# A change to a kernel

A Trainium2 kernel in raw Bass for eight cores. Each change is traced through the code before it is run; then its result is given, and at the end why.

## The inputs

From the reference program:

~~~python
D_MODEL = 1024
BATCH = 16
SEQ = 2048
DEPTH = 1
CHUNK = 64
Q_BLOCK = 128
MIX_WIDTH = D_MODEL
LRU_WIDTH = MIX_WIDTH // 2
LRU_BLOCKS = 8
LRU_BLOCK_DIM = LRU_WIDTH // LRU_BLOCKS
LRU_CONV = 4
LRU_C = 8.0
DIFF_WIDTH = MIX_WIDTH - LRU_WIDTH
DIFF_HEADS = 4
DIFF_VDIM = DIFF_WIDTH // DIFF_HEADS
DIFF_QK = DIFF_VDIM // 2
REL_BUCKETS = 32
REL_MAX_DIST = 128
FFN_MULT = 3
D_FF = FFN_MULT * D_MODEL
FFN_CONV = 3
EPS = 1e-6
SUBLN_EPS = 1e-5
NEG_INF = -1e30
IN_COLS = 2 * LRU_WIDTH + 2 * DIFF_WIDTH + DIFF_WIDTH
kernel_name = "hymba_rglru_diffattn_convffn"
def setup_inputs(seed: int = 0) -> dict:
    key = jax.random.key(seed)
    ks = jax.random.split(key, 24)
    f32 = jnp.float32
    nrm = lambda k, shape, sc: jax.random.normal(k, shape, f32) * sc
    a_c = jax.random.uniform(ks[8], (DEPTH, LRU_WIDTH), f32, 0.9, 0.999)
    a = a_c ** (1.0 / LRU_C)
    lru_lambda = jnp.log(a) - jnp.log1p(-a)
    return {
        "x": nrm(ks[0], (BATCH, SEQ, D_MODEL), 1.0),
        "norm1_g": 1.0 + nrm(ks[1], (DEPTH, D_MODEL), 0.02),
        "w_in": nrm(ks[2], (DEPTH, D_MODEL, IN_COLS), D_MODEL ** -0.5),
        "lru_conv_w": nrm(ks[3], (DEPTH, LRU_CONV, LRU_WIDTH), LRU_CONV ** -0.5),
        "lru_conv_b": nrm(ks[4], (DEPTH, LRU_WIDTH), 0.01),
        "lru_wa": nrm(ks[5], (DEPTH, LRU_BLOCKS, LRU_BLOCK_DIM, LRU_BLOCK_DIM), LRU_BLOCK_DIM ** -0.5),
        "lru_ba": nrm(ks[6], (DEPTH, LRU_BLOCKS, LRU_BLOCK_DIM), 0.01),
        "lru_wx": nrm(ks[7], (DEPTH, LRU_BLOCKS, LRU_BLOCK_DIM, LRU_BLOCK_DIM), LRU_BLOCK_DIM ** -0.5),
        "lru_bx": nrm(ks[9], (DEPTH, LRU_BLOCKS, LRU_BLOCK_DIM), 0.01),
        "lru_lambda": lru_lambda,
        "diff_lq1": nrm(ks[10], (DEPTH, DIFF_QK), 0.1),
        "diff_lk1": nrm(ks[11], (DEPTH, DIFF_QK), 0.1),
        "diff_lq2": nrm(ks[12], (DEPTH, DIFF_QK), 0.1),
        "diff_lk2": nrm(ks[13], (DEPTH, DIFF_QK), 0.1),
        "diff_subln_g": 1.0 + nrm(ks[14], (DEPTH, DIFF_VDIM), 0.02),
        "rel_bias": nrm(ks[15], (REL_BUCKETS, DIFF_HEADS), 0.5),
        "w_out": nrm(ks[16], (DEPTH, MIX_WIDTH, D_MODEL), MIX_WIDTH ** -0.5),
        "norm2_g": 1.0 + nrm(ks[17], (DEPTH, D_MODEL), 0.02),
        "ffn_w_up": nrm(ks[18], (DEPTH, D_MODEL, 2 * D_FF), D_MODEL ** -0.5),
        "ffn_conv_w": nrm(ks[19], (DEPTH, FFN_CONV, D_FF), FFN_CONV ** -0.5),
        "ffn_conv_b": nrm(ks[20], (DEPTH, D_FF), 0.01),
        "ffn_w_down": nrm(ks[21], (DEPTH, D_FF, D_MODEL), D_FF ** -0.5),
        "final_norm_g": 1.0 + nrm(ks[22], (D_MODEL,), 0.02),
    }
~~~

## The kernel

This version passes the check below. Parts that the changes do not touch are left out, as marked.

~~~python
import math
from contextlib import ExitStack
import numpy as np
import concourse.bass as bass
import concourse.mybir as mybir
from concourse.bass_utils import run_bass_kernel_spmd
F32 = mybir.dt.float32
BF16 = mybir.dt.bfloat16
AF = mybir.ActivationFunctionType
ALU = mybir.AluOpType
AX = mybir.AxisListType
NCORES = 8
D = 1024
G = 512
LAMBDA_INIT = 0.8 - 0.6 * math.exp(-0.3 * 0)
EPS = 1e-6
SUBLN_EPS = 1e-5
NRING = 3
KVS = 4
SLACK = 2.0
TW = 516
class Buf:
    __slots__ = ("name", "w", "r")
    def __init__(self, name):
        self.name = name
        self.w = None
        self.r = {}
class Sched:
    NDS = 52
    def __init__(self, nc, stack):
        self.nc = nc
        self.eng = {"pe": nc.tensor, "act": nc.scalar, "dve": nc.vector, "pool": nc.gpsimd, "sp": nc.sync}
        self.prog = {k: [] for k in self.eng}
        self.sems = {}
        for k in ["pe", "act", "dve", "pool"]:
            self.sems[("e", k)] = stack.enter_context(nc.semaphore("s_" + k))
        for i in range(self.NDS):
            self.sems[("d", i)] = stack.enter_context(nc.semaphore("d%d" % i))
        self.ecount = {k: 0 for k in self.eng}
        self.dcount = [0] * self.NDS
        self.dpool = {"sp": list(range(0, 24)), "pool": list(range(24, 52))}
        self.dnext = {"sp": 0, "pool": 0}
        self.waited = {k: {} for k in self.eng}
        self.free_at = {k: 0.0 for k in self.eng}
        self.done_at = {}
        self.wire = {"sp": 0.0, "pool": 0.0}
        self.func_set = None
    def _need(self, eng, reads, writes):
        need = {}
        def add(s, v):
            if need.get(s, 0) < v:
                need[s] = v
        for b in reads:
            if b.w is not None:
                add(*b.w)
        for b in writes:
            if b.w is not None:
                add(*b.w)
            for s, v in b.r.items():
                add(s, v)
        if eng == "pe":
            need.pop(("e", "pe"), None)
        return need
    def _deps(self, eng, need):
        out = []
        for s, v in need.items():
            if self.waited[eng].get(s, 0) >= v:
                continue
            self.waited[eng][s] = v
            out.append((s, v))
        return out
    def _update(self, reads, writes, tok):
        s, v = tok
        for b in reads:
            if b.r.get(s, 0) < v:
                b.r[s] = v
        for b in writes:
            b.w = tok
            b.r = {}
    def start_of(self, eng, reads, writes):
        t = self.free_at[eng]
        for s, v in self._need(eng, reads, writes).items():
            d = self.done_at[(s, v)] + (0.06 if s == ("e", eng) else 0.15)
            if d > t:
                t = d
        return t
    def op(self, eng, fn, reads=(), writes=(), dur=0.5, gap=0.0):
        t = self.start_of(eng, reads, writes)
        waits = self._deps(eng, self._need(eng, reads, writes))
        self.ecount[eng] += 1
        tok = (("e", eng), self.ecount[eng])
        self.prog[eng].append((fn, waits, tok[0], 1))
        self._update(reads, writes, tok)
        self.free_at[eng] = t + dur
        self.done_at[tok] = t + dur + gap
        return tok
    def dma(self, q, out, in_, reads=(), writes=(), nbytes=0, rate=None, **kw):
        rate = rate or (300e3 if q == "sp" else 220e3)
        t = self.start_of(q, reads, writes)
        waits = self._deps(q, self._need(q, reads, writes))
        pool_ = self.dpool[q]
        i = pool_[self.dnext[q] % len(pool_)]
        self.dnext[q] += 1
        s = ("d", i)
        prev = self.dcount[i]
        if prev and self.waited[q].get(s, 0) < prev:
            self.waited[q][s] = prev
            waits.append((s, prev))
            t = max(t, self.done_at[(s, prev)])
        self.dcount[i] += 16
        tok = (s, self.dcount[i])
        self.prog[q].append((lambda e: e.dma_start(out=out, in_=in_, **kw), waits, s, 16))
        self._update(reads, writes, tok)
        self.free_at[q] = t + 0.1
        o = "pool" if q == "sp" else "sp"
        t0 = max(self.wire[q], t)
        dt = nbytes / rate
        share = min(dt, max(0.0, self.wire[o] - t0))
        self.wire[q] = t0 + dt + share
        self.done_at[tok] = self.wire[q] + 4.0
        return tok
    def wait_all(self, eng, toks):
        waits = []
        for s, v in toks:
            if self.waited[eng].get(s, 0) < v:
                self.waited[eng][s] = v
                waits.append((s, v))
        self.prog[eng].append((None, waits, None, 0))
    def emit(self, block):
        def mk(k):
            def body(e):
                for fn, waits, sem, inc in self.prog[k]:
                    for s, v in waits:
                        e.wait_ge(self.sems[s], v)
                    if fn is not None:
                        ins = fn(e)
                        ins.then_inc(self.sems[sem], inc)
            return body
        block.tensor(mk("pe"))
        block.scalar(mk("act"))
        block.vector(mk("dve"))
        block.gpsimd(mk("pool"))
        block.sync(mk("sp"))
class Chain:
    __slots__ = ("gen", "prio", "seq", "req")
    def __init__(self, gen, prio, seq):
        self.gen = gen
        self.prio = prio
        self.seq = seq
        self.req = next(gen, None)
class Flow:
    def __init__(self, sched, pools):
        self.s = sched
        self.pools = {k: list(range(n)) for k, n in pools.items()}
        self.marks = set()
        self.live = []
        self.n = 0
        self.mode = "exp"
    def go(self, gen, prio):
        self.n += 1
        c = Chain(gen, prio, self.n)
        if c.req is not None:
            self.live.append(c)
            self.live.sort(key=lambda c: (c.prio, c.seq))
    def _step(self, c, value=None):
        try:
            c.req = c.gen.send(value)
        except StopIteration:
            c.req = None
            self.live.remove(c)
    def _settle(self):
        moved = True
        while moved:
            moved = False
            for c in list(self.live):
                while c.req is not None and c.req[0] not in ("op", "dma"):
                    k = c.req[0]
                    if k == "get":
                        free = self.pools[c.req[1]]
                        if not free:
                            break
                        self._step(c, free.pop(0))
                    elif k == "put":
                        self.pools[c.req[1]].append(c.req[2])
                        self._step(c)
                    elif k == "need":
                        if c.req[1] not in self.marks:
                            break
                        self._step(c)
                    elif k == "mark":
                        self.marks.add(c.req[1])
                        self._step(c)
                    elif k == "go":
                        g, p = c.req[1], c.req[2]
                        self._step(c)
                        self.go(g, p)
                    elif k == "mode":
                        self.mode = c.req[1]
                        self._step(c)
                    moved = True
    def run(self):
        s = self.s
        while self.live:
            self._settle()
            best = None
            for c in self.live:
                r = c.req
                if r[0] == "op":
                    if r[6] is not None and r[6] != self.mode:
                        continue
                    t = s.start_of(r[1], r[4], r[5])
                elif r[0] == "dma":
                    t = s.start_of(r[1], r[4], r[5])
                else:
                    continue
                key = (round(t, 3), c.prio, c.seq)
                if best is None or key < best[0]:
                    best = (key, c)
            if best is None:
                if self.live:
                    raise RuntimeError("stuck: " + " ".join("%s:%s" % (c.req[0], c.req[1]) for c in self.live))
                break
            c = best[1]
            r = c.req
            if r[0] == "op":
                dur = r[2]
                if r[6] is not None and r[6] != s.func_set:
                    s.func_set = r[6]
                    dur += 1.3
                tok = s.op(r[1], r[3], r[4], r[5], dur, r[7])
            else:
                tok = s.dma(r[1], r[2], r[3], r[4], r[5], r[6], **(r[7] if len(r) > 7 else {}))
            self._step(c, tok)
def t_pe(cols, n=1):
    return n * (cols / 2400.0 + 0.0025)
def t_act(cols):
    return 0.19 + cols / 1200.0
def t_dve(cols, rate=1):
    return 0.16 + cols / (880.0 * (1.6 if rate == 2 else 1.0))
def t_pool(cols, two=True):
    return 0.18 + cols * (0.0021 if two else 0.001)
def o_pe(dur, fn, reads, writes):
    return ("op", "pe", dur, fn, reads, writes, None, 0.15)
def o_act(cols, fn, reads, writes, tset=None):
    return ("op", "act", t_act(cols), fn, reads, writes, tset, 0.1)
def o_dve(cols, fn, reads, writes, rate=1):
    return ("op", "dve", t_dve(cols, rate), fn, reads, writes, None, 0.08)
def o_pool(cols, fn, reads, writes, two=True, dur=None):
    return ("op", "pool", t_pool(cols, two) if dur is None else dur, fn, reads, writes, None, 0.05)
class Pack:
    def __init__(self):
        self.cols = []
        self.off = {}
        self.n = 0
    def add(self, name, arr):
        arr = np.ascontiguousarray(arr, dtype=np.float32).reshape(128, -1)
        self.off[name] = (self.n, arr.shape[1])
        self.cols.append(arr)
        self.n += arr.shape[1]
    def build(self):
        return np.ascontiguousarray(np.concatenate(self.cols, axis=1))
def _rel_bucket_np(rel):
    half = 16
    max_exact = 8
    ret = (rel > 0).astype(np.int32) * half
    n = np.abs(rel)
    nf = np.maximum(n, 1).astype(np.float32)
    large = max_exact + (np.log(nf / max_exact) / math.log(128 / max_exact) * (half - max_exact)).astype(np.int32)
    large = np.minimum(large, half - 1)
    return ret + np.where(n < max_exact, n, large)
def _chunkT(v, nchunk):
    return np.asarray(v, np.float32).reshape(nchunk, 128).T
# ... lines 273 to 314 left out
def slab_of(w):
    k = w.shape[0] // 128
    return w.reshape(k, 128, w.shape[1]).transpose(1, 0, 2).reshape(128, -1)
def build(nseq, S, pk_off, npar, st_off, nst):
    NG = S // G
    ngrp = nseq * NG
    NPRE = min(3, ngrp)
    PRE = [("k", 0), ("q", 0), ("v", 0), ("lrux", 0), ("k", 1), ("v", 1), ("gate", 0), ("k", 2), ("v", 2), ("q", 1)]
    nc = bass.Bass("TRN2", target_bir_lowering=False)
    x_d = nc.dram_tensor("x", [ngrp, 128, 8, G], F32, kind="ExternalInput").ap()
    wa_d = nc.dram_tensor("wa", [19, 128, 4096], F32, kind="ExternalInput").ap()
    wd_d = nc.dram_tensor("wd", [8, 128, 3072], F32, kind="ExternalInput").ap()
    par_d = nc.dram_tensor("params", [128, npar], F32, kind="ExternalInput").ap()
    stg_d = nc.dram_tensor("stage", [128, nst], F32, kind="ExternalInput").ap()
    out_d = nc.dram_tensor("out", [ngrp, 128, 8, G], F32, kind="ExternalOutput").ap()
    sa_d = nc.dram_tensor("wa16", [19, 128, 4096], BF16).ap()
    sh_d = nc.dram_tensor("h16", [128, 8 * G], BF16).ap()
    sd_d = nc.dram_tensor("wd16", [8, 128, 3072], BF16).ap()
    with ExitStack() as st:
        S_ = Sched(nc, st)
        T = lambda name, shape, dt: st.enter_context(nc.sbuf_tensor(name, shape, dt))
        NPOOL = {"G": 6, "N": 6, "L": 9, "O": 1}
        prm = T("prm", [128, npar], F32)
        ring = T("ring", [128, NRING, 4096], BF16)
        KT = T("KT", [128, KVS, 4, G], BF16)
        Va = T("Va", [128, KVS * 4, 4, 130], BF16)
        xp = T("xp", [128, 8, 2, G], F32)
        H = T("H", [128, 2, 8, G], BF16)
# ... lines 343 to 347 left out
        PT = T("PT", [128, 3, G], BF16)
        ob = T("ob", [128, 4, 128], BF16)
        bdw = T("bdw", [128, 2, 4, 128], BF16)
        ident = T("ident", [128, 128], BF16)
        ones = T("ones", [128, 128], F32)
        tG = T("tG", [128, NPOOL["G"], TW], F32)
        tN = T("tN", [128, NPOOL["N"], G], F32)
# ... lines 355 to 360 left out
        banks = [st.enter_context(nc.psum_tensor("pb%d" % i, [128, 512], F32)) for i in range(8)]
        block = st.enter_context(nc.Block())
        def pv(name, a=0, b=None):
            o, n = pk_off[name]
            return prm[:, o + a:o + (n if b is None else b)]
        stg = tG[:].rearrange("p a b -> p (a b)")
        def sv(name):
            o, n = st_off[name]
            return stg[:, o:o + n]
        SM = {}
        smn = [0]
        def smalloc(name, n):
            SM[name] = (smn[0], n)
            smn[0] += n
        def smv(name, a=0, b=None):
            o, n = SM[name]
            return sm[:, o + a:o + (n if b is None else b)]
        for name, n in [("lam", 1), ("neglam", 1), ("e1", 1), ("e2", 1), ("s1", 1), ("s2", 1), ("cneg", 4),
                        ("hba", 4), ("hbx", 4), ("cneg2", 4), ("lnhalf", 1), ("dummy", 1), ("subg2", 1), ("half", 1), ("eps", 1), ("seps", 1),
# ... lines 380 to 399 left out
        b_ob = Buf("ob")
        b_bdw, b_ident, b_ones = Buf("bdw"), Buf("ident"), Buf("ones")
        b_G, b_N, b_L, b_O = (nb(k, NPOOL[k]) for k in "GNLO")
        b_sm = {k: Buf("sm_" + k) for k in SM}
        b_lhalo = nb("lhalo", 4)
        b_lstate = nb("lstate", 4)
        b_fhalo = nb("fhalo", 24)
        b_ps = nb("ps", 8)
        b_out = Buf("out")
        DB = (5, 6, 7)
        SB = (0, 1)
        AC = 2
        out_toks = []
        op = S_.op
        SL_IN, SL_OUT, SL_UP = 0, 5, 7
        b_stage = b_G
# ... lines 416 to 420 left out
        nsmall = pk_off["biasT"][0]
        op("pool", lambda e: e.memset(ones[:], 1.0), writes=[b_ones])
        op("pool", lambda e: e.memset(smv("eps"), EPS), writes=[b_sm["eps"]])
        op("pool", lambda e: e.memset(smv("seps"), SUBLN_EPS), writes=[b_sm["seps"]])
# ... lines 425 to 428 left out
        op("act", lambda e: e.activation(out=smv("dummy"), in_=smv("half"), func=AF.Ln), [b_sm["half"]],
           [b_sm["dummy"]], 1.5)
        S_.func_set = "exp"
        t1 = tO[:, 0, 0:128]
        def setup():
            yield need(("pre_dma",))
            yield o_dve(128, lambda e: e.tensor_copy(out=ident[:], in_=sv("ident")), b_stage, [b_ident])
            for k, nm in enumerate(("lru_wa", "lru_wx")):
                yield o_dve(512, lambda e, k=k, nm=nm: e.tensor_copy(
                    out=bdw[:, k, :, :], in_=sv(nm).rearrange("p (c m) -> p c m", c=4)), b_stage, [b_bdw])
            for k, (a, b) in enumerate((("diff_lq1", "diff_lk1"), ("diff_lq2", "diff_lk2"))):
                s_n, e_n = "s%d" % (k + 1), "e%d" % (k + 1)
                yield o_dve(64, lambda e, a=a, b=b: e.tensor_tensor(out=t1[:, 0:64], in0=sv(a), in1=sv(b),
                                                                    op=ALU.mult), b_stage, [b_O[0]])
                yield o_dve(64, lambda e, s_n=s_n: e.tensor_reduce(out=smv(s_n), in_=t1[:, 0:64], axis=AX.X,
                                                                   op=ALU.add), [b_O[0]], [b_sm[s_n]])
                yield o_act(1, lambda e, s_n=s_n, e_n=e_n: e.activation(out=smv(e_n), in_=smv(s_n), func=AF.Exp),
                            [b_sm[s_n]], [b_sm[e_n]], "exp")
            yield o_dve(1, lambda e: e.tensor_tensor(out=smv("lam"), in0=smv("e1"), in1=smv("e2"), op=ALU.subtract),
                        [b_sm["e1"], b_sm["e2"]], [b_sm["lam"]])
            yield o_dve(1, lambda e: e.tensor_scalar(out=smv("neglam"), in0=smv("lam"), scalar1=-1.0,
                                                     scalar2=-LAMBDA_INIT, op0=ALU.mult, op1=ALU.add),
                        [b_sm["lam"]], [b_sm["neglam"]])
            yield o_act(4, lambda e: e.activation(out=smv("tmp4"), in_=pv("llam"), func=AF.Exp, scale=-1.0),
                        [b_prm], [b_sm["tmp4"]], "exp")
            yield o_act(4, lambda e: e.activation(out=smv("tmp4"), in_=smv("tmp4"), func=AF.Ln, bias=1.0, scale=1.0),
                        [b_sm["tmp4"]], [b_sm["tmp4"]], "exp")
            for dst, src, sb, k in (("cneg2", smv("tmp4"), b_sm["tmp4"], -4.0),
                                    ("cneg", smv("tmp4"), b_sm["tmp4"], -8.0),
                                    ("hba", pv("lba"), b_prm, 0.5), ("hbx", pv("lbx"), b_prm, 0.5),
                                    ("subg2", pv("subg"), b_prm, 1.0 - LAMBDA_INIT), ("farn", pv("farb"), b_prm, -1.0)):
                yield o_dve(4, lambda e, dst=dst, src=src, k=k: e.tensor_scalar(out=smv(dst), in0=src, scalar1=k,
                                                                                scalar2=None, op0=ALU.mult),
                            [sb], [b_sm[dst]])
            for h in range(4):
                yield o_act(256, lambda e, h=h: e.activation(out=pv("biasT", h * 256, h * 256 + 256),
                                                             in_=pv("biasT", h * 256, h * 256 + 256),
                                                             func=AF.Identity, bias=smv("farn", h, h + 1), scale=1.0),
                            [b_sm["farn"], b_bias], [b_bias])
            yield mark(("setup",))
        def go(gen, prio):
            return ("go", gen, prio)
        P_T, P_SMALL, P_EV, P_D, P_BG = 0, 1, 2, 3, 5
        def sooner(*ops, slack=0.0):
            end = lambda k: S_.start_of(ops[k][1], ops[k][4], ops[k][5]) + ops[k][2] - (slack if k == len(ops) - 1 else 0)
            return ops[min(range(len(ops)), key=end)]
        def copy_op(out, in_, reads, writes, cols=G, scale=1.0):
            a_ = o_act(cols, lambda e: e.activation(out=out, in_=in_, func=AF.Copy, scale=scale), reads, writes)
            if scale == 1.0:
                d_ = o_dve(cols, lambda e: e.tensor_copy(out=out, in_=in_), reads, writes)
            else:
                d_ = o_dve(cols, lambda e: e.tensor_scalar(out=out, in0=in_, scalar1=scale, scalar2=None, op0=ALU.mult),
                           reads, writes)
            return sooner(a_, d_)
        def first_of(g):
            return g % NG == 0
        def rstd_tail(acc):
            bk = yield get("bank")
            bank = DB[bk]
            yield o_pe(t_pe(4 * G), lambda e: e.matmul(banks[bank][:], lhsT=ones[:], rhs=tN[:, acc, :], start=True,
                                                       stop=True),
                       [b_ones, b_N[acc]], [b_ps[bank]])
            yield put("N", acc)
            return (yield from rstd_of(bk))
        def rstd_of(bk):
            bank = DB[bk]
            rb = yield get("N")
            yield o_act(G, lambda e: e.activation(out=tN[:, rb, :], in_=banks[bank][:], func=AF.Ln, scale=1.0 / D,
                                                  bias=smv("eps")),
                        [b_ps[bank], b_sm["eps"]], [b_N[rb]], "exp")
            yield put("bank", bk)
            yield o_act(G, lambda e: e.activation(out=tN[:, rb, :], in_=tN[:, rb, :], func=AF.Exp, scale=-0.5),
                        [b_N[rb]], [b_N[rb]], "exp")
            return rb
        def square_add(src, b_src, key, i, st_, on_act, add_dve=False):
            sq = yield get("N")
            a_ = o_act(G, lambda e: e.activation(out=tN[:, sq, :], in_=src, func=AF.Square), [b_src], [b_N[sq]])
            p_ = o_pool(G, lambda e: e.tensor_tensor(out=tN[:, sq, :], in0=src, in1=src, op=ALU.mult), [b_src], [b_N[sq]])
            yield a_ if on_act else sooner(a_, p_, slack=SLACK)
            if i:
                yield need((key, "sq", i - 1))
            if i == 0:
                st_["acc"] = sq
            else:
                acc = st_["acc"]
                fn = lambda e: e.tensor_tensor(out=tN[:, acc, :], in0=tN[:, acc, :], in1=tN[:, sq, :], op=ALU.add)
                d_, p_ = (o_(G, fn, [b_N[acc], b_N[sq]], [b_N[acc]]) for o_ in (o_dve, o_pool))
                yield d_ if add_dve else sooner(d_, p_, slack=SLACK)
                yield put("N", sq)
            yield mark((key, "sq", i))
        def scale_chunks(src_of, gname, hd, rb, key):
            for d in range(8):
                src, b_src = src_of(d)
                yield o_dve(G, lambda e, d=d, src=src: e.scalar_tensor_tensor(
                    out=hd[0][:, d, :], in0=src, scalar=pv(gname, d, d + 1), in1=tN[:, rb, :], op0=ALU.mult,
                    op1=ALU.mult), [b_src, b_N[rb], b_prm], [hd[1][d]])
            yield put("N", rb)
            yield mark(key)
        def x_src(tag, g, d):
            sl = xslots[(tag, g)]
            if len(sl) == 8:
                return tL[:, sl[d], 0:G], b_L[sl[d]]
            return xp[:, sl[d // 2], d % 2, :], b_x[sl[d // 2]][d % 2]
        def x_load(tag, g):
            sl = []
            for i in range(4):
                s_ = yield get("x")
                sl.append(s_)
                yield ("dma", "sp", xp[:, s_, :, :], x_d[g, :, 2 * i:2 * i + 2, :], [], b_x[s_], 512 << 10)
            xslots[(tag, g)] = sl
            yield mark((tag, g))
        def stage_load(i, half):
            sb = yield get("st")
            yield ("dma", "sp", xp[:, 4 + 2 * sb:6 + 2 * sb, :, :].rearrange("p a b c -> p (a b c)"),
                   wa_d[i, :, half * 2048:half * 2048 + 2048], [], b_x[4 + 2 * sb] + b_x[5 + 2 * sb], 1 << 20)
            staged[(i, half)] = sb
            yield mark(("st", i, half))
        staged = {}
        def stage_load_l(i):
            sl = []
            for d in range(8):
                sl.append((yield get("L")))
            assert sl == list(range(sl[0], sl[0] + 8))
            for half in range(2):
                a_ = sl[4 * half]
                yield ("dma", "sp", tL[:, a_:a_ + 4, 0:G],
                       wa_d[i, :, half * 2048:half * 2048 + 2048].rearrange("p (a b) -> p a b", a=4), [],
                       b_L[a_:a_ + 4], 1 << 20)
                staged[(i, half)] = sl[4 * half:4 * half + 4]
                yield mark(("st", i, half))
        def x_chain():
            for g in range(1, NPRE):
                yield from x_load("n1", g)
                if g > 1:
                    yield ("go", keep_h(g), P_D)
            yield from x_loader()
        def keep_h(g):
            yield need(("h1e", g))
            yield ("dma", "sp", sh_d, HT[g][0].rearrange("p a b -> p (a b)"), HT[g][1], [b_sh], 1 << 20)
            for kd in ("lrux", "gate", "q"):
                yield need(("u", kd, g - 1, 3))
            yield ("dma", "sp", HT[1][0].rearrange("p a b -> p (a b)"), sh_d, [b_sh], HT[1][1], 1 << 20)
            yield mark(("h1", g))
        def opening():
# ... lines 573 to 584 left out
            for n, (kind, i) in enumerate(slabs):
                if n in fresh and n > 2:
                    for half in range(2):
                        yield from stage_load(i, half)
# ... lines 589 to 594 left out
        def store_slab(m, i):
            yield need(("slab", m))
            r = pre_ring[i]
            yield ("dma", "sp", sa_d[i], rv(r)[:, 0:4096], b_rv(r), [b_sa[i]], 1 << 20)
            yield mark(("stored", i))
        def x_loader():
            for g in range(ngrp):
                if g > 0:
                    yield need(("load_res", g))
                yield from x_load("res", g)
                if NPRE <= g + 2 < ngrp:
                    yield from x_load("n1", g + 2)
        HT = [(H[:, 0], b_H[0]), (H[:, 1], b_H[1]), (aT[:, 0:8, :], b_aT[0:8]), (aT[:, 8:16, :], b_aT[8:16])]
        def h_of(g, early):
            return HT[g] if early or g == 0 else HT[1]
        def norm1(g, tag, early):
            hd = h_of(g, early)
            yield need((tag, g))
            st_ = {}
            key = (tag + "s", g)
            for d in range(8):
                src, b_src = x_src(tag, g, d)
                yield from square_add(src, b_src, key, d, st_, early, g < 2)
            rb = yield from rstd_tail(st_["acc"])
            if not early:
                for kd in ("lrux", "gate", "q"):
                    yield need(("u", kd, g - 1, 3))
# ... lines 622 to 627 left out
        def rv(r):
            return ring[:, r, :] if r < NRING else aT[:, 16:24, :].rearrange("p a b -> p (a b)")
        def b_rv(r):
            return [b_ring[r]] if r < NRING else b_aT[16:24]
        def mm8(bank, r, c, hd):
            def f(e):
                for kk in range(8):
                    last = e.matmul(banks[bank][:], lhsT=rv(r)[:, kk * 512 + c * 128:kk * 512 + (c + 1) * 128],
                                    rhs=hd[0][:, kk, :], start=(kk == 0), stop=(kk == 7))
                return last
            return o_pe(t_pe(G, 8), f, b_rv(r) + hd[1], [b_ps[bank]])
        def mmv(bank, r, t, hd):
            def f(e):
                for kk in range(8):
                    last = e.matmul(banks[bank][:], lhsT=hd[0][:, kk, t * 128:(t + 1) * 128],
                                    rhs=rv(r)[:, kk * 512:(kk + 1) * 512], start=(kk == 0), stop=(kk == 7))
                return last
            return o_pe(t_pe(G, 8), f, b_rv(r) + hd[1], [b_ps[bank]])
        def mmo(bank, r, c):
            def f(e):
                for kk in range(8):
                    last = e.matmul(banks[bank][:], lhsT=rv(r)[:, kk * 512 + c * 128:kk * 512 + (c + 1) * 128],
                                    rhs=mixT[:, kk, :], start=(kk == 0), stop=(kk == 7))
                return last
            return o_pe(t_pe(G, 8), f, b_rv(r) + b_mix, [b_ps[bank]])
        def mmd(bank, r, part):
            def f(e):
                for kk in range(8 * part, 8 * part + 8):
                    last = e.matmul(banks[bank][:], lhsT=rv(r)[:, kk * 128:(kk + 1) * 128], rhs=aT[:, kk, :],
                                    start=(kk == 0), stop=(kk == 23))
                return last
            return o_pe(t_pe(G, 8), f, b_rv(r) + b_aT[8 * part:8 * part + 8], [b_ps[bank]])
        def fin_q(g, h, bk):
            bank = DB[bk]
            if g > 0:
                yield need(("tq", g - 1, h))
            for c in range(2):
                lo, hi = c * 64, c * 64 + 64
                yield copy_op(qz[lo:hi, h, c, :], banks[bank][lo:hi, :], [b_ps[bank]], [b_q[h]], G, 0.125)
            yield put("bank", bk)
            yield mark(("q", g, h))
        def fin_k(g, h, bk):
            bank = DB[bk]
            if g >= KVS:
                yield need(("tq", g - 1, h))
            yield copy_op(KT[:, g % KVS, h, :], banks[bank][:], [b_ps[bank]], [b_K[g % KVS][h]])
            yield put("bank", bk)
            yield mark(("k", g, h))
        def fin_v(g, t, bk):
            bank = DB[bk]
            if g >= KVS:
                yield need(("tpv", g - 1, 3))
            yield copy_op(Va[:, (g % KVS) * 4 + t, :, 0:128], banks[bank][:].rearrange("p (h e) -> p h e", h=4),
                          [b_ps[bank]], [b_V[g % KVS][t]])
            yield put("bank", bk)
            yield mark(("v", g, t))
        def fin_gate(g, c, bk):
            bank = DB[bk]
            if g > 0:
                yield need(("lru", g - 1, c))
            yield o_act(G, lambda e: e.activation(out=gg[:, c, :], in_=banks[bank][:], func=AF.Gelu_apprx_tanh),
                        [b_ps[bank]], [b_gg[c]], "gelu")
            yield put("bank", bk)
            yield mark(("gg", g, c))
        def back_to_exp():
            return o_act(1, lambda e: e.activation(out=smv("dummy"), in_=smv("half"), func=AF.Ln), [b_sm["half"]],
                         [b_sm["dummy"]], "exp")
        def gate_alone(g):
            yield need(("u", "gate", g, 0))
            if g > 0:
                yield need(("lru", g - 1, 3))
            yield ("mode", "gelu")
            for c in range(4):
                yield need(("gg", g, c))
                yield need(("tanh", g, c))
            yield ("mode", "exp")
            yield back_to_exp()
# ... lines 705 to 749 left out
        def lru(g, c, xc):
# ... lines 751 to 762 left out
            for which, hb in ((0, "hba"), (1, "hbx")):
# ... lines 764 to 769 left out
                yield o_pe(t_pe(G), lambda e, which=which, bank=bank: e.matmul(
                    banks[bank][:], lhsT=bdw[:, which, c, :], rhs=xcb[:, lk, :], start=True, stop=True),
                           [b_bdw, b_xcb[lk]], [b_ps[bank]])
                yield o_act(G, lambda e, bank=bank, t_=t_, hb=hb: e.activation(
                    out=tL[:, t_, 0:G], in_=banks[bank][:], func=AF.Tanh, scale=0.5, bias=smv(hb, c, c + 1)),
                            [b_ps[bank], b_sm[hb]], [b_L[t_]], "gelu")
                yield put("bank", bk)
            yield put("lru", lk)
# ... lines 778 to 788 left out
            def a(dst, src, func, extra, **kw):
                return o_act(G, lambda e: e.activation(out=tL[:, dst, 0:G], in_=tL[:, src, 0:G], func=func, **kw),
                             [b_L[src]] + extra, [b_L[dst]], "exp")
# ... lines 792 to 814 left out
        def fin_upg(f, fc, bk):
            bank = DB[bk]
            gb = yield get("G")
            if first_of(f):
                yield o_dve(2, lambda e: e.memset(tG[:, gb, 0:2], 0.0), [], [b_G[gb]])
            else:
                yield o_pool(2, lambda e: e.tensor_copy(out=tG[:, gb, 0:2], in_=fhalo[:, fc, :]), [b_fhalo[fc]],
                             [b_G[gb]], dur=0.45)
            yield o_act(G, lambda e: e.activation(out=tG[:, gb, 2:514], in_=banks[bank][:], func=AF.Copy),
                        [b_ps[bank]], [b_G[gb]])
            w = lambda j: pv("fcw", fc * 3 + j, fc * 3 + j + 1)
            ga = yield get("G")
            yield o_act(G, lambda e: e.activation(out=tG[:, ga, 0:G], in_=banks[bank][:], func=AF.Identity, scale=w(2),
                                                  bias=pv("fcb", fc, fc + 1)), [b_ps[bank], b_prm], [b_G[ga]])
            yield put("bank", bk)
            yield o_pool(2, lambda e: e.tensor_copy(out=fhalo[:, fc, :], in_=tG[:, gb, 512:514]), [b_G[gb]],
# ... lines 831 to 839 left out
        def fin_val(f, fc, bk):
            bank = DB[bk]
            yield need(("gelu", f, fc // 4))
            yield o_dve(G, lambda e: e.tensor_tensor(out=aT[:, fc, :], in0=banks[bank][:], in1=aT[:, fc, :],
                                                     op=ALU.mult), [b_ps[bank], b_aT[fc]], [b_aT[fc]])
            yield put("bank", bk)
            yield mark(("val", f, fc))
        res_state = {}
        def fin_res(kind, f, d, bk):
            bank = DB[bk]
            yield need(("res", f))
            s_, k = xslots[("res", f)][d // 2], d % 2
            xs = xp[:, s_, k, :]
            yield o_dve(G, lambda e: e.tensor_tensor(out=xs, in0=banks[bank][:], in1=xs, op=ALU.add),
                        [b_ps[bank], b_x[s_][k]], [b_x[s_][k]])
            yield put("bank", bk)
            st_ = res_state.setdefault((kind, f), {})
            yield from square_add(xs, b_x[s_][k], (kind, f), d, st_, True, kind == "down" and f == ngrp - 1)
            if d < 7:
                return
# ... lines 860 to 870 left out
            for i in range(4):
# ... lines 872 to 877 left out
                tk = yield ("dma", "sp", out_d[f, :, 2 * i:2 * i + 2, :], xp[:, sl[i], :, :], b_x[sl[i]], [b_out],
                            512 << 10)
                out_toks.append(tk)
                yield put("x", sl[i])
            yield put("N", rb)
        def attention(g, pace):
# ... lines 884 to 892 left out
            for n, (h, j, c) in enumerate(tiles):
                if pace is not None:
                    yield need(("d", pace(n / len(tiles))))
                s_ = yield get("S")
                bank = SB[s_]
                i0 = max(0, j - qt * 4)
                N = (4 - i0) * 128
                slot = (base + j // 4) % KVS
                jj = j % 4
                yield o_pe(t_pe(N), lambda e, bank=bank, N=N, slot=slot, h=h, jj=jj, c=c, i0=i0: e.matmul(
                    banks[bank][:, 0:N], lhsT=KT[:, slot, h, jj * 128:(jj + 1) * 128], rhs=qz[:, h, c, i0 * 128:G],
                    start=True, stop=True), [b_K[slot][h], b_q[h]], [b_ps[bank]])
                if j == nj - 1 and c == 1:
                    yield mark(("tq", g, h))
                yield go(tile(g, n, h, j, c, s_, i0, N, slot, nj, n == len(tiles) - 1), P_T)
        def tile(g, n, h, j, c, s_, i0, N, slot, nj, last_tile):
# ... lines 909 to 917 left out
            if wn:
                bias_ap = pv("biasT", h * 256 + boff, h * 256 + boff + wn)
                yield o_dve(wn, lambda e: e.tensor_tensor(out=banks[bank][:, 0:wn], in0=banks[bank][:, 0:wn],
                                                          in1=bias_ap, op=ALU.add), [b_ps[bank], b_bias], [b_ps[bank]])
            p = yield get("PT")
            yield o_act(N, lambda e: e.activation(out=PT[:, p, 0:N], in_=banks[bank][:, 0:N], func=AF.Exp),
                        [b_ps[bank]], [b_PT[p]], "exp")
            yield put("S", s_)
            if n:
                yield need(("pv", g, n - 1))
            if j == 0 and c == 0 and (g, h) != (0, 0):
                yield need(("acc", g - 1, 3) if h == 0 else ("acc", g, h - 1))
            def f(e):
                for il in range(i0, 4):
                    ab, off = (AC + c, il * 130) if il < 3 else (AC + 2, c * 130)
                    st_flag = j == 0 and (il == 0 or (il == 3 and c == 0))
                    last = e.matmul(banks[ab][:, off:off + 129], lhsT=PT[:, p, (il - i0) * 128:(il - i0 + 1) * 128],
                                    rhs=Va[:, slot * 4 + j % 4, h, 0:129], start=st_flag, stop=(j == qt * 4 + il),
                                    skip_group_check=True)
                return last
            wb = [b_ps[AC + c], b_ps[AC + 2]] if i0 < 3 else [b_ps[AC + 2]]
            yield o_pe(t_pe(129, 4 - i0), f, [b_PT[p], b_V[slot][j % 4]], wb)
            yield put("PT", p)
            yield mark(("pv", g, n))
            if j == nj - 1 and c == 1:
                yield mark(("tpv", g, h))
                yield go(head_norm(g, h), P_SMALL)
        def head_norm(g, h):
            rs3 = smv("rs").rearrange("p (c r) -> p c r", c=2)
            for c in range(2):
                src = banks[AC + c][:, 0:390].rearrange("p (r w) -> p r w", w=130)[:, :, 128:129]
                dst = smv("rs", 4 * c, 4 * c + 3).rearrange("p (r o) -> p r o", o=1)
                yield o_dve(3, lambda e, src=src, dst=dst: e.reciprocal(out=dst, in_=src), [b_ps[AC + c]],
                            [b_sm["rs"]])
            src = banks[AC + 2][:, 0:260].rearrange("p (r w) -> p r w", w=130)[:, :, 128:129]
            yield o_dve(2, lambda e, src=src: e.reciprocal(out=rs3[:, :, 3:4], in_=src), [b_ps[AC + 2]], [b_sm["rs"]])
            yield o_dve(4, lambda e: e.tensor_scalar(out=smv("rs2n"), in0=smv("rs", 4, 8), scalar1=smv("neglam"),
                                                     scalar2=None, op0=ALU.mult), [b_sm["rs"], b_sm["neglam"]],
# ... lines 956 to 958 left out
            yield o_dve(384, lambda e: e.tensor_tensor(
                out=o3[:, 0:3, :], in0=banks[AC][:, 0:390].rearrange("p (r w) -> p r w", w=130)[:, :, 0:128],
                in1=smv("rs", 0, 3).unsqueeze(2).to_broadcast([128, 3, 128]), op=ALU.mult), [b_ps[AC], b_sm["rs"]],
                        [b_O[o]])
            yield o_dve(128, lambda e: e.tensor_scalar(out=o3[:, 3, :], in0=banks[AC + 2][:, 0:128],
                                                       scalar1=smv("rs", 3, 4), scalar2=None, op0=ALU.mult),
                        [b_ps[AC + 2], b_sm["rs"]], [b_O[o]])
            for il in range(4):
                src = banks[AC + 1][:, il * 130:il * 130 + 128] if il < 3 else banks[AC + 2][:, 130:258]
                bb = b_ps[AC + 1] if il < 3 else b_ps[AC + 2]
                yield o_dve(128, lambda e, il=il, src=src: e.scalar_tensor_tensor(
                    out=o3[:, il, :], in0=src, scalar=smv("rs2n", il, il + 1), in1=o3[:, il, :], op0=ALU.mult,
# ... lines 971 to 986 left out
            bk = yield get("bank")
            bank = DB[bk]
            pbf = banks[bank][:].bitcast(BF16)
            def f(e):
                for il in range(4):
                    last = e.transpose(pbf[:, il * 128:(il + 1) * 128], ob[:, il, :], ident[:])
                return last
            yield o_pe(t_pe(128, 4), f, [b_ob, b_ident], [b_ps[bank]])
            yield put("ob", 0)
            if g > 0:
                yield need(("u", "wout", g - 1, 7))
            yield o_act(G, lambda e: e.activation(out=mixT[:, 4 + h, :], in_=pbf[:, 0:G], func=AF.Identity,
                                                  scale=smv("subg2")), [b_ps[bank], b_sm["subg2"]], [b_mix[4 + h]])
            yield put("bank", bk)
            yield mark(("mixa", g, h))
        units = []
        def add(kind, g, idxs):
            for i in idxs:
                units.append((kind, g, i))
        def window(f):
            g = f + 1
# ... lines 1008 to 1029 left out
        def slab_key(u):
            kind, g, i = u
            if kind in ("lrux", "gate", "q", "k", "v"):
                return ("a", SL_IN + ("lrux", "gate", "q", "k", "v").index(kind))
            if kind == "wout":
                return ("a", SL_OUT + i // 4)
            if kind == "upg":
                return ("a", SL_UP + i // 4)
            if kind == "val":
                return ("a", SL_UP + 6 + i // 4)
            return ("d", i)
        slabs = []
        slab_no = []
        for i, u in enumerate(units):
            k = slab_key(u)
            if k in slabs and (i < npre_units or u[0] in ("k", "v") and u[1] < NPRE):
                slab_no.append(slabs.index(k))
                continue
            if not slabs or slab_no[-1] != len(slabs) - 1 or slabs[-1] != k:
                slabs.append(k)
            slab_no.append(len(slabs) - 1)
        slab_end = {n: i for i, n in enumerate(slab_no)}
        pos = {u: i for i, u in enumerate(units)}
        ring_of = {}
        fresh = set()
        seen = set()
        for n, key in enumerate(slabs):
            if key[0] == "a" and key not in seen:
                seen.add(key)
                fresh.add(n)
        n_pre = max(slab_no[:npre_units]) + 1
        pre_ring = {}
        PRE_RING = {0: (0, None), 1: (2, None), 2: (1, None), 3: (3, None), 4: (3, 3)}
        def loader():
            for n, (kind, i) in enumerate(slabs):
                if n in PRE_RING:
                    r, behind = PRE_RING[n]
                    if behind is not None:
                        yield need(("slab_end", behind))
                else:
                    r = yield get("ring")
                if n in fresh:
                    for half in range(2):
# ... lines 1073 to 1078 left out
                        else:
                            src = xp[:, 4 + 2 * sb:6 + 2 * sb, :, :].rearrange("p a b c -> p (a b c)")
                            b_src = b_x[4 + 2 * sb] + b_x[5 + 2 * sb]
                        if n == 0 and half == 1:
                            yield o_act(2048, lambda e, dst=dst, src=src: e.activation(out=dst, in_=src, func=AF.Copy),
                                        b_src, b_rv(r))
# ... lines 1085 to 1096 left out
                    pre_ring[i] = r
                    if n not in (0, 1, 2, 4):
                        yield ("dma", "sp", sa_d[i], rv(r)[:, 0:4096], b_rv(r), [b_sa[i]], 1 << 20)
                    continue
                if kind == "a":
                    yield ("dma", "sp", ring[:, r, :], sa_d[i], [b_sa[i]], [b_ring[r]], 1 << 20)
                elif b_sd[i].w is None:
                    yield ("dma", "pool", ring[:, r, 0:3072], wd_d[i], [], [b_ring[r]], 3 << 19,
                           {"max_dma_last_dim": 4096})
# ... lines 1106 to 1110 left out
        def give_back(n, r):
            yield need(("stored", slabs[n][1]))
            if r < NRING:
                yield put("ring", r)
        def store_down(i, r):
            yield ("dma", "sp", sd_d[i], ring[:, r, 0:3072], [b_ring[r]], [b_sd[i]], 3 << 18)
        FIN = {"q": fin_q, "k": fin_k, "v": fin_v, "gate": fin_gate, "lrux": fin_lrux, "upg": fin_upg, "val": fin_val}
        abreast = set()
        def dense():
            for i, (kind, g, k) in enumerate(units):
                n = slab_no[i]
                yield need(("slab", n))
                r = ring_of[n]
                early = i < npre_units or kind in ("k", "v") and g < NPRE
                hb = h_of(g, early)
                if kind in ("q", "k", "v", "gate", "lrux"):
                    yield need(("h1e" if early or g < 2 else "h1", g))
                elif kind == "wout" and k == 0:
                    for j in range(4):
                        yield need(("mixa", g, j))
# ... lines 1131 to 1133 left out
                if (kind, g, k) in abreast:
                    continue
                if i + 2 < len(units) and k == 0 and (kind == "upg" or (kind, g) == ("k", 0)):
                    hd = hb if kind == "k" else HT[0]
                    bks = []
                    for c in range(3):
                        bks.append((yield get("bank")))
                        abreast.add((kind, g, c))
                    for kk in range(8):
                        def f(e, kk=kk, bks=bks, r=r, hd=hd):
                            for c in range(3):
                                last = e.matmul(banks[DB[bks[c]]][:],
                                                lhsT=rv(r)[:, kk * 512 + c * 128:kk * 512 + (c + 1) * 128],
                                                rhs=hd[0][:, kk, :], start=(kk == 0), stop=(kk == 7))
                            return last
                        yield o_pe(t_pe(G, 3), f, b_rv(r) + [hd[1][kk]], [b_ps[DB[b]] for b in bks])
                    for c in range(3):
                        yield mark(("u", kind, g, c))
# ... lines 1152 to 1154 left out
                bk = yield get("bank")
                bank = DB[bk]
                if kind in ("q", "k", "gate", "lrux"):
                    yield mm8(bank, r, k, hb)
                elif kind == "v":
                    yield mmv(bank, r, k, hb)
                elif kind == "wout":
                    yield mmo(bank, r, k % 4)
                elif kind in ("upg", "val"):
                    yield mm8(bank, r, k % 4, HT[0])
                else:
                    for part in range(3):
                        for fc in range(8 * part, 8 * part + 8):
                            yield need(("val", g, fc))
                        yield mmd(bank, r, part)
                if slab_end[n] == i:
                    yield mark(("slab_end", n))
                    if n in PRE_RING and n != 3:
                        yield ("go", give_back(n, r), P_D)
                    elif r < NRING:
                        yield put("ring", r)
                yield mark(("u", kind, g, k))
                yield mark(("d", i))
                if kind in FIN:
                    yield go(FIN[kind](g, k, bk), P_EV)
                else:
                    yield go(fin_res(kind, g, k, bk), P_EV)
                if kind == "q" and k == 3 and g + 1 < ngrp or (kind == "val" and k == 23):
                    yield mark(("load_res", g if kind == "val" else -1))
                if kind == "val" and k == 23:
                    yield mark(("load_res", g + 1))
        WEIGHT = {"upg": 0.2, "val": 1.4, "wout": 1.1, "down": 4.6, "lrux": 0.3, "gate": 0.3, "q": 1.0, "k": 1.0,
                  "v": 1.0}
        weight = [0.0]
        for kind, g, i in units:
            weight.append(weight[-1] + WEIGHT[kind])
        def pacer(p0, p1):
            def pace(x):
                w = weight[p0] + x * (weight[p1] - weight[p0])
                p = p0
                while p < p1 and weight[p + 1] <= w:
                    p += 1
                return p
            return pace
        fl = Flow(S_, {"bank": 3, "S": 2, "PT": 3, "ring": NRING, "x": 8, "lru": 2, "ob": 1, "st": 2, **NPOOL})
        fl.pools["x"] = [0, 1, 2, 3]
        fl.pools["ring"] = []
        fl.go(setup(), P_SMALL)
        fl.go(opening(), P_D)
        fl.go(loader(), P_D)
        fl.go(dense(), P_D)
        for g in range(ngrp):
            p0 = max(pos[("q", g, 3)], pos[("k", g, 3)], pos[("v", g, 3)])
            if g + 1 < ngrp:
                p1 = pos[("q", g + 1, 0)]
            else:
                p1 = pos[("down", g - 1, 0)] if g > 0 else p0 + 1
            p1 = max(p0 + 1, p1 - (4 if g + 1 < ngrp else 8))
            if g < NPRE:
                fl.go(norm1(g, "n1", True), -1)
            else:
                fl.go(norm1(g, "n1", False), P_SMALL)
            fl.go(attention(g, pacer(p0, p1) if g else None), P_T)
        fl.go(gate_alone(0), P_EV)
        for f in range(ngrp):
            for half in range(2):
                g = f + 1
                fl.go(gelu_batch(f, half, g if half == 0 and 1 <= g < ngrp else None), P_EV)
        fl.run()
        S_.wait_all("sp", out_toks)
        S_.emit(block)
    return nc, S_
_CACHE = {}
def layout(inputs, nseq, S, ncores):
    pk, stp = pack_params(inputs)
    params = pk.build()
    stage = stp.build()
    key = (nseq, S)
    if key not in _CACHE:
        _CACHE[key] = build(nseq, S, pk.off, pk.n, stp.off, stp.n)[0]
    nc = _CACHE[key]
    f32 = lambda a: np.asarray(a, np.float32)
    x = f32(inputs["x"])
    w_in, w_out = f32(inputs["w_in"][0]), f32(inputs["w_out"][0])
    w_up, w_dn = f32(inputs["ffn_w_up"][0]), f32(inputs["ffn_w_down"][0])
    cols = [w_in[:, i * 512:(i + 1) * 512] for i in range(5)] + [w_out[:, i * 512:(i + 1) * 512] for i in range(2)]
    cols += [w_up[:, i * 512:(i + 1) * 512] for i in range(12)]
    wa = np.ascontiguousarray(np.stack([slab_of(c) for c in cols]))
    wd = np.ascontiguousarray(np.stack([slab_of(w_dn[:, i * 128:(i + 1) * 128]) for i in range(8)]))
    in_maps = []
    for c in range(ncores):
        xs = x[c * nseq:(c + 1) * nseq].reshape(nseq * S // G, G, 8, 128).transpose(0, 3, 2, 1)
        in_maps.append({"x": np.ascontiguousarray(xs), "wa": wa, "wd": wd, "params": params, "stage": stage})
    return nc, in_maps
def _run(inputs, nseq, S, ncores):
    nc, in_maps = layout(inputs, nseq, S, ncores)
    res = run_bass_kernel_spmd(nc, in_maps, core_ids=list(range(ncores)))
    outs = [np.asarray(r["out"], np.float32).reshape(nseq * S // G, 128, 8, G).transpose(0, 3, 2, 1).reshape(nseq, S, D)
            for r in res.results]
    return np.ascontiguousarray(np.concatenate(outs, axis=0))
def kernel(**inputs):
    x = inputs["x"]
    B, S, _ = x.shape
    nseq = B // NCORES
    return _run(inputs, nseq, S, NCORES)
~~~

## The check

Each version is built for the chip and then run in the instruction-level simulator with its race detector on. The run must end, and the outputs must be finite and agree with the reference within bounds. A version can fail by a data race, a semaphore race, a deadlock, NaN or inf, wrong values, a read of memory that it has not written, or a refusal by the build. The simulator fills memory that was never written with NaN and refuses most reads of bytes that still belong to an earlier tile. The race detector takes semaphore waits and drains, with what follows from them, as order. Queue order serves between TensorE's matmuls and transposes, except in the row-tile case below; on another engine it does not order a compute instruction's write after an earlier compute instruction's read, whatever the distance. It also counts as data races, when nothing orders them, two engines on one PSUM bank and 32-partition quadrant, reads included; two matmuls from different row tiles of one tiling mode into one bank and quadrant; and two Pool instructions in which different Q7 cores both read or both write the same 16 partitions, the cores being counted from each operand's start partition. A wait on an engine's compute instruction covers its earlier compute instructions. Most reads of SBUF or PSUM bytes last written under another tensor's name are refused, padding included.

## Change 1, to the kernel above

~~~diff
--- before.py
+++ after.py
@@ -18,6 +18,10 @@
 NRING = 3
 KVS = 4
 SLACK = 2.0
+FILL = 0.85
+FILL_OPEN, FILL_MIN = 0.7, 2.2
+OPENING_US = 330.0
+FILL_US = 4 * 128 / 2400.0
 TW = 516
 class Buf:
     __slots__ = ("name", "w", "r")
@@ -156,6 +160,7 @@
         self.live = []
         self.n = 0
         self.mode = "exp"
+        self.filler = None
     def go(self, gen, prio):
         self.n += 1
         c = Chain(gen, prio, self.n)
@@ -224,6 +229,12 @@
             r = c.req
             if r[0] == "op":
                 dur = r[2]
+                if r[1] == "pe" and self.filler is not None:
+                    wait = s.start_of("pe", r[4], r[5]) - s.free_at["pe"]
+                    k = int(FILL * wait / FILL_US)
+                    if wait > (FILL_OPEN if s.free_at["pe"] < OPENING_US else FILL_MIN):
+                        fn, reads = self.filler(k)
+                        s.op("pe", fn, reads, (), k * FILL_US)
                 if r[6] is not None and r[6] != s.func_set:
                     s.func_set = r[6]
                     dur += 1.3
@@ -1197,6 +1208,17 @@
                 return p
             return pace
         fl = Flow(S_, {"bank": 3, "S": 2, "PT": 3, "ring": NRING, "x": 8, "lru": 2, "ob": 1, "st": 2, **NPOOL})
+        def filler(k):
+            first = not filled
+            filled.append(k)
+            def f(e):
+                for i in range(k):
+                    last = e.matmul(banks[AC + 2][:, 384:512], lhsT=ones[:], rhs=ones[:], start=first and i == 0,
+                                    stop=True, skip_group_check=True)
+                return last
+            return f, [b_ones]
+        filled = []
+        fl.filler = filler
         fl.pools["x"] = [0, 1, 2, 3]
         fl.pools["ring"] = []
         fl.go(setup(), P_SMALL)
~~~

### Trace

**Step 1. The hunks.**
- Hunk 1 adds `FILL = 0.85`, `FILL_OPEN, FILL_MIN = 0.7, 2.2`, `OPENING_US = 330.0` and `FILL_US = 4 * 128 / 2400.0` (0.2133 µs).
- Hunk 2 adds `self.filler = None` to `Flow`.
- Hunk 3, in `Flow.run`, inserts `s.op("pe", fn, reads, (), k * FILL_US)` before a waiting PE op. It touches semaphore `s_pe`, `ecount["pe"]` and `free_at["pe"]`. Its writes list is `()`.
- Hunk 4 defines `filler(k)`: k fp32 matmuls `ones[:] x ones[:]` into `banks[AC + 2][:, 384:512]` (bank 4, 128 partitions), with reads `[b_ones]`. `start` is true only on the very first one.

**Step 2. The count k.** Can `f` run with k = 0 and leave `last` unbound?
- The smallest wait that fires is just above 0.7, and int(0.85 × 0.7 / 0.2133) = int(2.79) = 2.
- After 330 µs it is int(0.85 × 2.2 / 0.2133) = int(8.77) = 8.
- A 5 µs wait gives 19 matmuls.

So k ≥ 2 and `return last` is always bound.

**Step 3. Operand legality.**
- `ones` is `[128, 128]` F32 in SBUF. It serves as the stationary operand (K = 128, M = 128) and the moving operand (N = 128).
- The output is fp32 PSUM, bytes 1536 to 2047 of the 2 KiB bank, so it stays inside one bank.
- The matmul builder loads fp32 weights itself.
- No SBUF or PSUM tensor is added.

Nothing printed here invites a build refusal.

**Step 4. Who writes `ones` first.** The writer is `op("pool", lambda e: e.memset(ones[:], 1.0), writes=[b_ones])`, issued before `fl.run()`. The filler reads `[b_ones]`, so `_need` adds that pool token and the first filler waits on `s_pool`. The token already has a `done_at` entry, so `start_of` finds its key. The read is ordered.

**Step 5. Semaphore `s_pe` and deadlock.**
- The filler goes through `s.op`, which raises `ecount["pe"]` by one. `emit` attaches `then_inc` to the last matmul.
- If the filler takes value n, the real op takes n + 1, and its token is the one `_update` stores in the buffers. Counts and waits stay consistent.
- The filler waits only on the pool memset, so it closes no cycle.
- The filler ends before the real op's start, because k × `FILL_US` ≤ 0.85 × wait. One exception is possible on the first filler if the memset were late. The modelled order is therefore essentially unchanged.

**Step 6. Written-bits of bank 4.** The Trainium skill, "PSUM — Partial Sum Buffer", states that a first matmul clears the bits of the whole bank on the quadrants it writes. Does the single `start=True` filler clear an open PV group?
- The first filler fires at the first PE op that waits over 0.7 µs.
- `free_at["pe"]` starts at 0.0. Every printed PE op depends on data behind a DMA, whose `done_at` carries `+ 4.0`. The first filler therefore precedes the first real PE op, long before any `tile`.
- Later fillers use `start=False` and clear nothing.
- The PV matmul with `j == 0 and il == 3 and c == 0` clears bank 4's bits each head. The next filler then overwrites columns 384:512 with 128.0, and later ones add 128 each.

These values stay finite.

**Step 7. Column overlap in bank 4.**
- PV writes `off = c * 130`, width 129: columns 0:129 and 130:259.
- `head_norm` reads `[:, 0:260]` (columns 128 and 258 through the view), `[:, 0:128]` and `[:, 130:258]`.
- The filler's 384:512 is disjoint from all of these, and no printed line reads it.

No output value depends on the filler's bytes.

**Step 8. Filler against other TensorE writes.** The filler and the PV matmuls both use all 128 rows, so they are not different row tiles. The check accepts queue order between them.

**Step 9. Filler against VectorE reads of bank 4.** The same skill page warns that different columns of one bank and quadrant still collide between two engines. The check counts this as a race, reads included. The VectorE reads are:
- `e.reciprocal(out=rs3[:, :, 3:4], in_=src)` with `[b_ps[AC + 2]]`;
- `tensor_scalar(out=o3[:, 3, :], in0=banks[AC + 2][:, 0:128], ...)`;
- the `il = 3` trip of `scalar_tensor_tensor` on `banks[AC + 2][:, 130:258]`.

All three span 128 partitions, as the filler does. What orders them against a filler?
- PV declares `wb = [b_ps[AC + c], b_ps[AC + 2]]`. Its `_need` collects the VectorE readers from `b.r`, and the readers wait on `b.w`.
- The filler declares writes `()`. It waits on no `s_dve` value, and `b_ps[4].w` never holds its token.
- Only inherited order remains. A filler issued before the head's last PV is covered, since a wait on that PV's `s_pe` value covers earlier PE instructions. A filler issued after a PE wait on `s_dve` past the last read is covered too.
- A filler between those two points is unordered, unless VectorE waits on a later PE instruction before its bank 4 reads, or a chain of waits through another engine orders the two.

**Step 10. Does a filler land in that window?**
- Head (0, 0): after the PV with `j == nj - 1 and c == 1`, `go(head_norm(g, h), P_SMALL)` starts the VectorE chain.
- Its printed ops cost at least 3 × 0.16 + 0.16 + 0.60 + 0.31 + 4 × 0.31 ≈ 2.8 µs, plus gaps.
- The next head's first PV waits at `need(("acc", g, h - 1))`, then on the readers of `b_ps[2]` and `b_ps[4]`.
- If that PV is the chosen op with a long wait, the filler is appended to `prog["pe"]` ahead of it. The PV's `wait_ge` on `s_dve` is emitted with the PV, after the filler. The filler then writes bank 4 while the reads it should follow are unconfirmed.
- For g = 0, `pace` is `None`. If this falls before 330 µs, the threshold is only 0.7.
- A middle head meets the same window with score and dense matmuls. A wait above the threshold there can also give an unordered filler.
- Last head of the last group: no PV follows. The transposes read `b_ob`, which is downstream of `head_norm`, and they wait through its VectorE chain unless other PE work fills the time. A filler placed before them can be left with no order with the bank 4 reads.
- With `ngrp = 2 × 4 = 8` and 4 heads, there are 32 such windows.

The line marking `"acc"`, the producer of `ob` and the `window` ordering are left out. The printed lines show no wait sure to cover the filler.

**Step 11. Weighing.** Steps 2 to 8 close: legal operands, an ordered read of `ones`, consistent `s_pe` counts, an early single `start`, and disjoint columns. Step 9 stays open. TensorE writes bank 4 on all four quadrants with no declared write, while `head_norm` reads that bank on VectorE. The schedule is fixed at build time, and it takes only one unordered filler in one of 32 windows, which step 10 makes very likely. A pass would need every PE wait in those windows to stay under the threshold, or VectorE to wait on a PE instruction after the filler before its bank 4 reads, or a chain of waits through another engine to order each filler. The forecast is a PSUM bank conflict reported as a data race, probably at one of the first `head_norm` chains.

Verdict before the run: it fails with a data race (chance of passing: 7 in 100).

### Result

The version failed with a data race.

~~~text
PsumBankConflict: PSUM bank conflict (core 0): DVE READ(pb4) and the earlier PE WRITE(pb4) both use PSUM bank 4, partitions 0-31, and nothing orders them: the earlier instruction is PE instruction #497 and engine DVE is only synchronized with PE instructions through #486.
Prior Instruction I-633 :  PE Matmult out=[dt.float32@pb4_set+384:[[512, 128], [1, 128]]] in=[dt.float32@ones_set:[[128, 128], [1, 128]], dt.float32@ones_set:[[128, 128], [1, 128]]] start_tensor_calc=False stop_tensor_calc=True tile_size=(128, 128) tile_position=(0, 0)  update:S[s_pe]++1
Current Instruction I-16512 : DVE TensorScalarPtr out=[dt.float32@tO_set+384:[[512, 128], [1, 128]]] in=[dt.float32@pb4_set+130:[[512, 128], [1, 128]], dt.float32@sm_set+47:[[128, 128], [1, 1]], dt.float32@tO_set+384:[[512, 128], [1, 128]]] op0=AluOpType.mult reverse0=False op1=AluOpType.add reverse1=False apply_transpose=False is_tensor_scalar_addr=False is_scalar_tensor_tensor=True is_tensor_tensor_scan=False negate_second_output=False  update:S[s_dve]++1
~~~

## Trying a fix

Steps 9 and 10 found it: PE #497 is a filler matmul writing `pb4_set+384`, and the DVE read at `pb4_set+130` is synchronized only through #486. The filler must declare bank 4 as written, and its room must be measured from when that bank is free.

~~~diff
--- before.py
+++ after.py
@@ -231,9 +231,9 @@
                 dur = r[2]
                 if r[1] == "pe" and self.filler is not None:
-                    wait = s.start_of("pe", r[4], r[5]) - s.free_at["pe"]
+                    reads, writes = self.fill_bufs
+                    wait = s.start_of("pe", r[4], r[5]) - s.start_of("pe", reads, writes)
                     k = int(FILL * wait / FILL_US)
                     if wait > (FILL_OPEN if s.free_at["pe"] < OPENING_US else FILL_MIN):
-                        fn, reads = self.filler(k)
-                        s.op("pe", fn, reads, (), k * FILL_US)
+                        s.op("pe", self.filler(k), reads, writes, k * FILL_US)
                 if r[6] is not None and r[6] != s.func_set:
                     s.func_set = r[6]
@@ -1217,7 +1217,8 @@
                                     stop=True, skip_group_check=True)
                 return last
-            return f, [b_ones]
+            return f
         filled = []
         fl.filler = filler
+        fl.fill_bufs = ([b_ones], [b_ps[AC + 2]])
         fl.pools["x"] = [0, 1, 2, 3]
         fl.pools["ring"] = []
~~~

With `b_ps[AC + 2]` declared, a filler waits for the recorded VectorE reads, and later reads wait for its token. Every wait names an instruction already issued, so no cycle appears. A later PV follows in PE queue order. Subtracting the filler's own start keeps k at 2 or more. The schedule shifts, which could expose a left-out undeclared access of bank 4, but the printed accesses all declare it. A pass is likely. Chance of passing: 90 in 100.

The patched version passed the check.

The run confirms that the patched lines order the fillers against `head_norm`'s reads of bank 4; the patched version was not run on a chip. It cures the fault and keeps the fillers, giving up those in a wait for that bank's readers, and `head_norm`'s later reads wait for fillers. "its room must be measured" overstates: the declared write alone gives the order, and the measured room only chooses when and how many. The two parts were not run apart. The try's "the printed accesses all declare it" goes too far: the reads list of `scalar_tensor_tensor`, the reader in the message, is in the left-out lines. Only the line that sets `bb` is printed, and that `bb` stands in that list is inferred.

## Why change 1 failed

Two engines on one PSUM bank and 32-partition quadrant must be ordered even when their columns are disjoint. The check states it, and the Trainium skill, "PSUM — Partial Sum Buffer", agrees. Before the change, the PV matmuls were the printed writers of bank 4, and `wb`, which always lists `b_ps[AC + 2]`, put them in order with VectorE's reads. A chip would be harmed whenever the two overlap in time: that page reports error status 1004 and mostly wrong read data (not run).

The trace in hindsight. Step 9 decided it. One slip is harmless: step 6 counts 128 for each filler, but each of a filler's k matmuls adds 128, and the first one after a clear writes it, so the first filler after a clear leaves 128 × k in columns 384:512 and a later one adds 128 × k; the values stay finite and no printed line reads them. The result settles step 10's doubt: a filler does land inside a `head_norm` window. Step 10's particular case, a filler ahead of the next head's first PV, depended on the left-out `"acc"` mark and `window` ordering; the message does not name the op that the filler preceded, nor the head. Step 6's claim that the first filler precedes the first real PE op assumed no PE op in the left-out set-up lines. The trace named no second fault, and the patched version showed none.

To carry over. When a change adds an access to a PSUM bank in a kernel whose waits come from declared reads and writes, check that the declared lists order it against every other engine's access to that bank and 32-partition quadrant, reads included. Unused columns of a bank that another engine reads or writes may be used, but only with that order.
